# Retimed attention output accumulation, first-group query loads and compression tail

A Trainium2 kernel in Tile, reviewed for correctness before it was run.

## The reference

~~~python
import math
import jax, jax.numpy as jnp
from jax import lax
import numpy as np
D_MODEL = 2048
BATCH = 1
SEQ = 512
DEPTH = 1
PLE_DIM = 256
MIX_WIDTH = D_MODEL
LRU_WIDTH = MIX_WIDTH // 2
LRU_BLOCKS = 16
LRU_BLOCK_DIM = LRU_WIDTH // LRU_BLOCKS
CONV_WIDTH = 4
LRU_C = 8.0
HEAD_DIM = 64
N_HEADS = (MIX_WIDTH - LRU_WIDTH) // HEAD_DIM
N_KV = 4
HEADS_PER_KV = N_HEADS // N_KV
KV_W = N_KV * HEAD_DIM
CMP_LEN = 32
CMP_STRIDE = 16
CMP_HIDDEN = 256
SEL_BLOCK = 64
N_SELECT = 16
N_LOCAL_FORCED = 2
WINDOW = 512
Q_BLOCK = 128
SEL_Q_CHUNK = 32
N_BUCKETS = 32
MAX_DISTANCE = 128
D_FF = 4 * D_MODEL
NORM_EPS = 1e-6
NEG_INF = -1e30
FORCE_SCORE = 1e4
IN_SIZES = (LRU_WIDTH, LRU_WIDTH, N_HEADS * HEAD_DIM, KV_W, KV_W, KV_W, KV_W, KV_W, KV_W, 3 * N_HEADS)
IN_DIM = sum(IN_SIZES)
SPLIT_POINTS = tuple(int(v) for v in np.cumsum(IN_SIZES)[:-1])
kernel_name = "hymba_rglru_nsa_hybrid_layer"
def rms_norm(x, g):
    xf = x.astype(jnp.float32)
    y = xf * lax.rsqrt(jnp.mean(xf * xf, axis=-1, keepdims=True) + NORM_EPS)
    return (y * g.astype(jnp.float32)).astype(x.dtype)
def rel_bucket(dist):
    n = jnp.maximum(dist, 0)
    max_exact = N_BUCKETS // 2
    nf = jnp.maximum(n, 1).astype(jnp.float32)
    large = max_exact + (jnp.log(nf / max_exact) / math.log(MAX_DISTANCE / max_exact)
                         * (N_BUCKETS - max_exact)).astype(jnp.int32)
    large = jnp.minimum(large, N_BUCKETS - 1)
    return jnp.where(n < max_exact, n, large)
def rglru_mixer(u, gate_in, conv_w, conv_b, wa, ba, wx, bx, lam):
    B, S = u.shape[0], u.shape[1]
    up = jnp.pad(u, ((0, 0), (CONV_WIDTH - 1, 0), (0, 0)))
    xc = conv_b + sum(up[:, k:k + S] * conv_w[k] for k in range(CONV_WIDTH))
    xb = xc.reshape(B, S, LRU_BLOCKS, LRU_BLOCK_DIM)
    r = jax.nn.sigmoid(jnp.einsum('bsni,nij->bsnj', xb, wa) + ba).reshape(B, S, LRU_WIDTH)
    ig = jax.nn.sigmoid(jnp.einsum('bsni,nij->bsnj', xb, wx) + bx).reshape(B, S, LRU_WIDTH)
    log_a = -LRU_C * r.astype(jnp.float32) * jax.nn.softplus(-lam.astype(jnp.float32))
    a = jnp.exp(log_a)
    b = jnp.sqrt(-jnp.expm1(2.0 * log_a)) * (ig * xc).astype(jnp.float32)
    def combine(left, right):
        a1, b1 = left
        a2, b2 = right
        return a1 * a2, a2 * b1 + b2
    _, h = lax.associative_scan(combine, (a, b), axis=1)
    return h.astype(u.dtype) * jax.nn.gelu(gate_in)
def nsa_mixer(q, k_c, v_c, k_s, v_s, k_w, v_w, gates,
              pe_k, w1_k, w2_k, pe_v, w1_v, w2_v, rel_bias):
    B, S = q.shape[0], q.shape[1]
    G, R, dk = N_KV, HEADS_PER_KV, HEAD_DIM
    q = q.reshape(B, S, G, R, dk)
    k_c, v_c, k_s, v_s, k_w, v_w = [t.reshape(B, S, G, dk) for t in (k_c, v_c, k_s, v_s, k_w, v_w)]
    scale = dk ** -0.5
    pos = jnp.arange(S, dtype=jnp.int32)
    bias_tab = rel_bias.astype(jnp.float32).reshape(N_BUCKETS, G, R)
    n_cmp = (S - CMP_LEN) // CMP_STRIDE + 1
    cmp_idx = np.arange(n_cmp)[:, None] * CMP_STRIDE + np.arange(CMP_LEN)[None, :]
    def compress(t, pe, w1, w2):
        blk = t[:, cmp_idx] + pe[:, None, :]
        blk = blk.transpose(0, 1, 3, 2, 4).reshape(B, n_cmp, G, CMP_LEN * dk)
        return jax.nn.gelu(blk @ w1) @ w2
    kc = compress(k_c, pe_k, w1_k, w2_k)
    vc = compress(v_c, pe_v, w1_v, w2_v)
    cmp_end = jnp.asarray(np.arange(n_cmp) * CMP_STRIDE + CMP_LEN - 1, dtype=jnp.int32)
    dist_c = pos[:, None] - cmp_end[None, :]
    valid_c = dist_c >= 0
    bias_c = bias_tab[rel_bucket(dist_c)].transpose(2, 3, 0, 1)
    s_c = jnp.einsum('bsgrd,bngd->bgrsn', q, kc).astype(jnp.float32) * scale + bias_c
    s_c = jnp.where(valid_c, s_c, NEG_INF)
    any_c = (pos >= CMP_LEN - 1)[:, None]
    p_c = jax.nn.softmax(s_c, axis=-1) * any_c
    o_c = jnp.einsum('bgrsn,bngd->bsgrd', p_c.astype(vc.dtype), vc)
    n_sel = S // SEL_BLOCK
    ratio_sel = SEL_BLOCK // CMP_STRIDE
    ratio_cmp = CMP_LEN // CMP_STRIDE
    jj_np = np.arange(n_sel)[:, None, None]
    ci = ratio_sel * jj_np + np.arange(ratio_sel)[None, :, None] - np.arange(ratio_cmp)[None, None, :]
    jb = np.broadcast_to(jj_np, ci.shape)
    ok = (ci >= 0) & (ci < n_cmp)
    M = np.zeros((n_cmp, n_sel), np.float32)
    np.add.at(M, (ci[ok], jb[ok]), 1.0)
    imp = jnp.einsum('bgrsn,nj->bgsj', p_c, jnp.asarray(M))
    jj = jnp.arange(n_sel, dtype=jnp.int32)
    dblk = (pos // SEL_BLOCK)[:, None] - jj[None, :]
    forced = (jj[None, :] == 0) | ((dblk >= 0) & (dblk < N_LOCAL_FORCED))
    causal_blk = dblk >= 0
    imp = jnp.where(forced, FORCE_SCORE, jnp.where(causal_blk, imp, -FORCE_SCORE))
    n_top = min(N_SELECT, n_sel)
    _, sel_idx = lax.top_k(imp, n_top)
    kb = k_s.reshape(B, n_sel, SEL_BLOCK, G, dk).transpose(0, 3, 1, 2, 4)
    vb = v_s.reshape(B, n_sel, SEL_BLOCK, G, dk).transpose(0, 3, 1, 2, 4)
    n_ch = S // SEL_Q_CHUNK
    q_ch = q.reshape(B, n_ch, SEL_Q_CHUNK, G, R, dk).transpose(1, 0, 2, 3, 4, 5)
    idx_ch = sel_idx.reshape(B, G, n_ch, SEL_Q_CHUNK, n_top).transpose(2, 0, 1, 3, 4)
    pos_ch = pos.reshape(n_ch, SEL_Q_CHUNK)
    b_ar = jnp.arange(B)[:, None, None]
    g_ar = jnp.arange(G)[None, :, None]
    g_ar4 = jnp.arange(G)[None, :, None, None]
    n_keys = n_top * SEL_BLOCK
    in_blk = jnp.arange(SEL_BLOCK, dtype=jnp.int32)
    def sel_chunk(args):
        qc, ic, tc = args
        flat = ic.reshape(B, G, SEL_Q_CHUNK * n_top)
        ks = kb[b_ar, g_ar, flat].reshape(B, G, SEL_Q_CHUNK, n_keys, dk)
        vs = vb[b_ar, g_ar, flat].reshape(B, G, SEL_Q_CHUNK, n_keys, dk)
        kpos = (ic[..., None] * SEL_BLOCK + in_blk).reshape(B, G, SEL_Q_CHUNK, n_keys)
        dist = tc[None, None, :, None] - kpos
        bias = bias_tab[rel_bucket(dist), g_ar4].transpose(0, 1, 4, 2, 3)
        s = jnp.einsum('bqgrd,bgqkd->bgrqk', qc, ks).astype(jnp.float32) * scale + bias
        s = jnp.where((dist >= 0)[:, :, None], s, NEG_INF)
        pr = jax.nn.softmax(s, axis=-1)
        return jnp.einsum('bgrqk,bgqkd->bqgrd', pr.astype(vs.dtype), vs)
    o_s = lax.map(sel_chunk, (q_ch, idx_ch, pos_ch))
    o_s = o_s.transpose(1, 0, 2, 3, 4, 5).reshape(B, S, G, R, dk)
    n_qb = S // Q_BLOCK
    band = Q_BLOCK + WINDOW
    kw_pad = jnp.pad(k_w, ((0, 0), (WINDOW, 0), (0, 0), (0, 0)))
    vw_pad = jnp.pad(v_w, ((0, 0), (WINDOW, 0), (0, 0), (0, 0)))
    kj = jnp.arange(band, dtype=jnp.int32)[None, :]
    dist_w = WINDOW + jnp.arange(Q_BLOCK, dtype=jnp.int32)[:, None] - kj
    band_ok = (dist_w >= 0) & (dist_w < WINDOW)
    bias_w = bias_tab[rel_bucket(dist_w)].transpose(2, 3, 0, 1)
    q_blk = q.reshape(B, n_qb, Q_BLOCK, G, R, dk).transpose(1, 0, 2, 3, 4, 5)
    starts = jnp.arange(n_qb, dtype=jnp.int32) * Q_BLOCK
    def win_block(args):
        qb, st = args
        kw = lax.dynamic_slice_in_dim(kw_pad, st, band, axis=1)
        vw = lax.dynamic_slice_in_dim(vw_pad, st, band, axis=1)
        ok_w = band_ok & (st - WINDOW + kj >= 0)
        s = jnp.einsum('bqgrd,bkgd->bgrqk', qb, kw).astype(jnp.float32) * scale + bias_w
        s = jnp.where(ok_w, s, NEG_INF)
        pr = jax.nn.softmax(s, axis=-1)
        return jnp.einsum('bgrqk,bkgd->bqgrd', pr.astype(vw.dtype), vw)
    o_w = lax.map(win_block, (q_blk, starts))
    o_w = o_w.transpose(1, 0, 2, 3, 4, 5).reshape(B, S, G, R, dk)
    gt = jax.nn.sigmoid(gates).reshape(B, S, G, R, 3)
    o = gt[..., 0:1] * o_c + gt[..., 1:2] * o_s + gt[..., 2:3] * o_w
    return o.reshape(B, S, N_HEADS * dk)
def setup_inputs(seed: int = 0) -> dict:
    key = jax.random.key(seed)
    ks = jax.random.split(key, 32)
    f32 = jnp.float32
    def nrm(k, shape, scale):
        return jax.random.normal(k, shape, f32) * scale
    def gain(k, shape):
        return 1.0 + 0.05 * jax.random.normal(k, shape, f32)
    a0 = jax.random.uniform(ks[10], (DEPTH, LRU_WIDTH), f32, 0.9, 0.999)
    return {
        "x": nrm(ks[0], (BATCH, SEQ, D_MODEL), 1.0),
        "p": nrm(ks[1], (DEPTH, BATCH, SEQ, PLE_DIM), 1.0),
        "norm_mix_pre": gain(ks[2], (DEPTH, D_MODEL)),
        "norm_mix_post": gain(ks[3], (DEPTH, D_MODEL)),
        "norm_mlp_pre": gain(ks[4], (DEPTH, D_MODEL)),
        "norm_mlp_post": gain(ks[5], (DEPTH, D_MODEL)),
        "w_in": nrm(ks[6], (DEPTH, D_MODEL, IN_DIM), D_MODEL ** -0.5),
        "conv_w": nrm(ks[7], (DEPTH, CONV_WIDTH, LRU_WIDTH), CONV_WIDTH ** -0.5),
        "conv_b": nrm(ks[8], (DEPTH, LRU_WIDTH), 0.02),
        "lru_wa": nrm(ks[9], (DEPTH, LRU_BLOCKS, LRU_BLOCK_DIM, LRU_BLOCK_DIM), LRU_BLOCK_DIM ** -0.5),
        "lru_ba": nrm(ks[11], (DEPTH, LRU_BLOCKS, LRU_BLOCK_DIM), 0.02),
        "lru_wx": nrm(ks[12], (DEPTH, LRU_BLOCKS, LRU_BLOCK_DIM, LRU_BLOCK_DIM), LRU_BLOCK_DIM ** -0.5),
        "lru_bx": nrm(ks[13], (DEPTH, LRU_BLOCKS, LRU_BLOCK_DIM), 0.02),
        "lru_lambda": jnp.log(a0 / (1.0 - a0)),
        "cmp_pe_k": nrm(ks[14], (DEPTH, CMP_LEN, HEAD_DIM), 0.1),
        "cmp_w1_k": nrm(ks[15], (DEPTH, CMP_LEN * HEAD_DIM, CMP_HIDDEN), (CMP_LEN * HEAD_DIM) ** -0.5),
        "cmp_w2_k": nrm(ks[16], (DEPTH, CMP_HIDDEN, HEAD_DIM), CMP_HIDDEN ** -0.5),
        "cmp_pe_v": nrm(ks[17], (DEPTH, CMP_LEN, HEAD_DIM), 0.1),
        "cmp_w1_v": nrm(ks[18], (DEPTH, CMP_LEN * HEAD_DIM, CMP_HIDDEN), (CMP_LEN * HEAD_DIM) ** -0.5),
        "cmp_w2_v": nrm(ks[19], (DEPTH, CMP_HIDDEN, HEAD_DIM), CMP_HIDDEN ** -0.5),
        "rel_bias": nrm(ks[20], (N_BUCKETS, N_HEADS), 0.1),
        "gnorm_lru": gain(ks[21], (DEPTH, LRU_WIDTH)),
        "gnorm_nsa": gain(ks[22], (DEPTH, N_HEADS * HEAD_DIM)),
        "w_out": nrm(ks[23], (DEPTH, MIX_WIDTH, D_MODEL), MIX_WIDTH ** -0.5),
        "mlp_w1": nrm(ks[24], (DEPTH, D_MODEL, D_FF), D_MODEL ** -0.5),
        "mlp_w2": nrm(ks[25], (DEPTH, D_FF, D_MODEL), D_FF ** -0.5),
        "ple_gate": nrm(ks[26], (DEPTH, D_MODEL, D_MODEL), D_MODEL ** -0.5),
        "ple_proj": nrm(ks[27], (DEPTH, PLE_DIM, D_MODEL), PLE_DIM ** -0.5),
    }
def reference(x, p, norm_mix_pre, norm_mix_post, norm_mlp_pre, norm_mlp_post, w_in,
              conv_w, conv_b, lru_wa, lru_ba, lru_wx, lru_bx, lru_lambda,
              cmp_pe_k, cmp_w1_k, cmp_w2_k, cmp_pe_v, cmp_w1_v, cmp_w2_v, rel_bias,
              gnorm_lru, gnorm_nsa, w_out, mlp_w1, mlp_w2, ple_gate, ple_proj):
    h = x
    for i in range(DEPTH):
        a = rms_norm(h, norm_mix_pre[i])
        z = a @ w_in[i]
        u, g_lru, q, kc, vc, ksel, vsel, kw, vw, gts = jnp.split(z, SPLIT_POINTS, axis=-1)
        y_lru = rglru_mixer(u, g_lru, conv_w[i], conv_b[i], lru_wa[i], lru_ba[i],
                            lru_wx[i], lru_bx[i], lru_lambda[i])
        y_nsa = nsa_mixer(q, kc, vc, ksel, vsel, kw, vw, gts,
                          cmp_pe_k[i], cmp_w1_k[i], cmp_w2_k[i],
                          cmp_pe_v[i], cmp_w1_v[i], cmp_w2_v[i], rel_bias)
        y = jnp.concatenate([rms_norm(y_lru, gnorm_lru[i]), rms_norm(y_nsa, gnorm_nsa[i])], axis=-1)
        h = h + rms_norm(y @ w_out[i], norm_mix_post[i])
        f = jnp.square(jax.nn.relu(rms_norm(h, norm_mlp_pre[i]) @ mlp_w1[i])) @ mlp_w2[i]
        h = h + rms_norm(f, norm_mlp_post[i])
        h = h + jax.nn.sigmoid(h @ ple_gate[i]) * (p[i] @ ple_proj[i])
    return h
_drawn_inputs = setup_inputs
def setup_inputs(seed=0):
    import zlib
    import numpy as np
    out = dict(_drawn_inputs(seed))
    spreads = {}
    factors = {'lru_ba': 24.023, 'lru_bx': 8.0, 'cmp_pe_k': 5.738}
    for name, (base, spread) in spreads.items():
        noise = np.random.default_rng([zlib.crc32(name.encode()), seed]).standard_normal(out[name].shape)
        drawn = base * np.exp(spread * noise) if base else spread * noise
        out[name] = __import__('jax').numpy.asarray(drawn.astype(out[name].dtype))
    for name, factor in factors.items():
        out[name] = (out[name] * factor).astype(out[name].dtype)
    return out
~~~

## The kernel before

This version passed the check below.

Parts that the change does not touch are left out, as marked.

~~~python
import math
from contextlib import ExitStack
import numpy as np
import concourse.bass as bass
import concourse.tile as tile
from concourse import mybir
F32 = mybir.dt.float32
F32R = mybir.dt.float32r
AF = mybir.ActivationFunctionType
ALU = mybir.AluOpType
AX = mybir.AxisListType
P = 128
S = 512
D = 2048
KT = D // P
DFF = 8192
LW = 1024
NH = 16
NG = 4
R = 4
HD = 64
NB = 4
NCMP = 31
NBUCK = 32
NEG = -1e30
EPS = 1e-6
FC = 16
NCHUNK = DFF // P // FC
FW = 10
F1, F2 = -48, -3
NTAB = 1039
H = S // 2
PRIO = 20000
HT = (1.75, 2.75, 4, 4.25, 4.75, 8.5, 10.75, 12.25)
HB = (0, 0.5, 0.75, 1, 2)
HB1 = (0, 0.75, 1, 1.25, 2)
RMT = 16.5
WO = (-12, -7.75, -6.75, -5.75)
NPL = 12
CU = (-6, -4.75, -3.5, -2.25, -1, -0.5, 0.25, 0.75, 4.25, 4.75, 5.25, 5.75, 7, 7.5, 8, 8.5)
CL = (-10, -7.5, -5, -2.75, 0.25, 0.75, 1.75, 5.25)
G6 = (-7, -6)
G4 = 21
LT = (0, 1, 2, 2.75, 3, 4.5, 5, 5.5, 6, 6, 6.75, 8, 8.5, 9.5, 10.5)
PA = (-12, -11, -10, -9, -8, -6)
S4 = 4.5
SX = 8.0
WSA = (-3.5, -2.25, -0.75)
GA = (-11, -10, -5, -4, -0.25, 0.75, 1.75, 2.75, 3.75, 4.75, 6, 6.5, 5.75, 7.75, 8.75, 9.25)
GV = (8.75, 9.75, 10.75)
GQ = (-9.5, -9.25, -9, -8.75)
HA = (-5, 6.5, 7, 12, 17.5, 18.5)
HSC = (0, 2, 4, 4)
HBI = (1, 3, 5, 5)
HEX = (2, 4, 6, 6)
HTU = (9.5, 10.5, 11.5, 12.5, 13.5)
HHI = (10.5, 11.5, 11.5, 13.5, 14.5)
HLO = (11.0, 12.0, 13.0, 14.0, 15.0)
HPV = (12.5, 13.5, 14.5, 15.5, 16.5)
HSQ = (19.5, 20.5)
PMX = (21, 23.5, 36.25, 40.25, 44.25, 48.25, 46.25)
YS = (18.25, 0.5)
GS = ()
SG = -2
SH = 0.25
GD = 5
GP = (7,)
GH = 6
GL = 11
GO = (-9, -8, -7, -6, -4.5, -3)
GG = (11, 13)
GX = (9, 11.5, 20, 22, 24, 26, 28)
RO0 = 0.75
RO1 = 0.75
RF0 = 0.75
RF1 = 0.75
GT8 = (1.75, 2.75, 4, 4.25, 5.25, 8.5, 10.5, 12.25)
SF = 0.7
PMG = (25.5, 28)
PLE1 = 4
BK = -0.5
XQ = -3.75
GT = -3.75
SB = 32
PP0 = 12
FW1 = 8
GTT = 3
X0 = 6
X1 = 2.5
XS = 0.45
# ... lines 91 to 95 left out
BMM = (2, 3)
BO = (0,)
BS = (4, 5)
BT = (6, 7, 1)
GE = 8
GE0 = 8
J0 = 2
RATE = 0.165
HS = 6.75
TURNS = ((0, 0), (0, 1), (1, 0), (1, 1), (0, 2))
HL = 5
AHEAD = HL - 1
ORDER = (1, 2, 6, 7, 5, 4, 3)
NAME = {1: "11", 2: "12", 6: "s2", 7: "21", 5: "s1", 3: "s2", 4: "22"}
GC1 = 0.7978845608028654 * 0.044715
GC0 = 0.7978845608028654
V_MIXPRE, V_MIXPOST, V_MLPPRE, V_MLPPOST = 0, 16, 32, 48
V_GLRU, V_GNSA, V_CW, V_CB, V_BA, V_BX, V_LAM = 64, 72, 80, 112, 120, 128, 136
V_N = 144
RIGHT = "right"
# ... lines 116 to 125 left out
class Build:
    def __init__(self, tc, ctx, A, out):
        self.tc, self.nc, self.ctx, self.A, self.out = tc, tc.nc, ctx, A, out
        self.T, self.hooks, self.strips, self.wait, self.hl, self.cur = {}, {}, [], [], {}, []
        self.now = None
    def pool(self, name, bufs=1, side=None, space=None, ctx=None):
        kw = {"reuse_waits": "tile"}
        if side is not None:
            kw["side"] = side
        if space is not None:
            kw["space"] = space
        if space == bass.MemoryType.DRAM:
            del kw["reuse_waits"]
        return (ctx or self.ctx).enter_context(self.tc.tile_pool(name=name, bufs=bufs, **kw))
    def split(self, hi, lo, src, gain=None, eng=None):
        nc = self.nc
        if gain is None:
            nc.scalar.activation(hi, src, AF.Copy)
            (eng or nc.vector).tensor_tensor(lo, src, f32(hi), op=ALU.subtract)
# ... lines 145 to 147 left out
    def mm3(self, ps, whi, wlo, ahi, alo, start, stop):
        mm = self.nc.tensor.matmul
        mm(ps, whi, ahi, start=start, stop=False)
        mm(ps, whi, alo, start=False, stop=False)
        mm(ps, wlo, ahi, start=False, stop=stop)
    def at(self, j, fn, *a):
        key = math.floor(4 * j + 0.5)
        assert self.now is None or key > self.now, (key, self.now)
        self.hooks.setdefault(key, []).append((fn, a))
    def fire(self, key):
        self.now = key
        for fn, a in self.hooks.pop(key, []):
            fn(*a)
    def flush(self):
        for w in self.wait:
            w[1](*w[2:])
        self.wait = []
    def go(self):
        n = len(self.strips)
        j = min(self.hooks) // 4
        while j < n or self.wait or self.hooks:
            self.T["j"] = j
            self.fire(4 * j)
            if 0 <= j + AHEAD < n:
                s = self.strips[j + AHEAD]
                hi = self.wp.tile([P, 512], F32R, tag="shi", name="shi", bufs=HL)
                lo = self.wp.tile([P, 512], F32R, tag="slo", name="slo", bufs=HL)
                self.split(hi, lo, s.src(), eng=s.lo)
                self.hl[j + AHEAD] = (hi, lo)
            for _ in range(2):
                if self.wait and self.wait[0][0] in self.T:
                    w = self.wait.pop(0)
                    w[1](*w[2:])
            for k in range(4):
                if k:
                    self.fire(4 * j + k)
                if 0 <= j < n:
                    self.strips[j].mm(j, k)
            self.hl.pop(j, None)
            j += 1
    def raw_tile(self):
        return self.wp.tile([P, 1024], F32, tag="raw", name="raw", bufs=5)
    def sum_tile(self, name="wsum"):
        return self.wp.tile([P, 1024], F32, tag="wsum", name=name, bufs=3)
    def bank(self, tag="mm"):
# ... lines 193 to 195 left out
        return self.ps.tile([P, S], F32, tag=f"b{b}", name="ps_" + tag, bufs=1)
# ... lines 197 to 203 left out
    def unit_x(self, shape=(P, 2, 2, H)):
        return self.T["cx"].tile(list(shape), F32R, tag="cx", name="cx", bufs=14)
    def unit_y(self, shape=(P, 2, 2, H)):
        return self.T["cy"].tile(list(shape), F32R, tag="cy", name="cy", bufs=10)
    def z_tile(self, name="z"):
        return self.T["zp"].tile([P, 2, S], F32, tag="z", name=name, bufs=self.T["zb"])
    def add_plain(self, base, src, acts, evict, cond, offs=(-7, -6, -5, -4)):
        q, st = {}, {}
        n = len(src)
        def load(i, c):
            q[i, c] = self.z_tile("zw").rearrange("p a n -> p (a n)") if n == 2 and c and cond == "Rm" else self.raw_tile()
            self.nc.sync.dma_start(q[i, c], src[i][:, c * 1024:(c + 1) * 1024])
        def mms(j, i, s, k):
            if i not in st:
                st[i] = self.bank()
            hi, lo = self.hl[j]
            u = acts[4 * s + k]
            self.mm3(st[i], hi[:, k * P:(k + 1) * P], lo[:, k * P:(k + 1) * P], u[:, 0], u[:, 1],
                     s + k == 0, s == 3 and k == 3)
        def mm(i, s):
            def f(j, k):
# ... lines 225 to 228 left out
                else:
                    mms(j, i, s, k)
                if s == 3 and k == 3:
                    self.wait.append((cond, evict, i, st[i], st))
            return f
# ... lines 234 to 239 left out
    def add_col(self, src, units, evict, lead=FW, extra=(), cond="zp"):
# ... lines 241 to 245 left out
        def mm(s):
            def f(j, k):
                if s + k == 0:
                    st.append(self.bank())
                hi, lo = self.hl[j]
                u = units[4 * s + k]
                self.mm3(st[0], hi[:, k * P:(k + 1) * P], lo[:, k * P:(k + 1) * P], u[:, 0], u[:, 1],
                         s + k == 0, s == n - 1 and k == 3)
                if s == n - 1 and k == 3:
                    self.wait.append((cond, evict, st[0]))
            return f
# ... lines 257 to 266 left out
    def sums(self, q, n, which):
# ... lines 268 to 280 left out
        else:
            g.tensor_tensor(q["s2"], q["12"], q["s2"], op=ALU.subtract)
    def add_pair(self, n, q, units, sink, last=False, lo=lambda p: None, extra=()):
        st = {}
        extra = list(extra)
        nk = n // 512
        def mm(p, s):
            def f(j, k):
                if s == 0 and k == 0:
                    if not self.cur:
                        self.cur = [self.bank().rearrange("p (a n) -> p a n", a=2)]
                    self.cur.append(("sn", sink, p, self.cur[0][:, len(self.cur) - 1, :], st))
                hi, lo = self.hl[j]
                u = units[p][2 * s + k // 2]
                self.mm3(self.cur[-1][3], hi[:, k * P:(k + 1) * P], lo[:, k * P:(k + 1) * P], u[:, k % 2, 0, :],
                         u[:, k % 2, 1, :], s + k == 0, s == nk - 1 and k == 3)
                if s == nk - 1 and k == 3 and (len(self.cur) == 3 or last and p == ORDER[-1]):
                    self.wait += self.cur[1:]
                    self.cur = []
            return f
        for p in ORDER:
            for s in range(nk):
                self.strips.append(Strip(lambda p=p, s=s: q[NAME[p]][:, s * 512:(s + 1) * 512], mm(p, s), lo(p)))
                if s == nk - 1 and extra:
                    x = extra.pop(0)
                    if x:
                        self.strips.append(x)
        self.strips.extend(extra)
    def pair_a(self, b, src, m, units, sink, last=False, first=False, offs=None, lo=lambda p: None, extra=()):
        q = {}
        for nm, o in zip(("11", "12", "21", "22"), offs or PA):
            self.at(b + (o // 2 if first else o), self.load_a, q, src, m, nm)
        for o, which in zip(WSA, (1, 2, 3)):
            self.at(b + o, self.sums, q, 1024, which)
        self.at(b + (SX if extra else S4), self.sums, q, 1024, 4)
        self.add_pair(1024, q, units, sink, last, lo, extra)
    def open_z(self, zb):
        T = self.T
# ... lines 319 to 324 left out
    def snap(self, st, nm):
        st[nm] = self.T["sn"].tile([P, H], F32, tag="sn" + nm, name="sn" + nm, bufs=1)
        return st[nm]
    def z_evict(self, p, ps, st, z=None):
        v = self.nc.vector
        if p == 1:
            st["z"] = z if z is not None else self.z_tile()
        z1, z2 = st["z"][:, 0, :], st["z"][:, 1, :]
        if p == 1:
# ... lines 334 to 386 left out
    def prep_a(self, ua, p, inside=False, lo=None):
        Y = [(self.y[i], self.y[4 + i]) for i in range(4)]
# ... lines 389 to 405 left out
    def rms_a(self, accs, n, name):
# ... lines 407 to 412 left out
        sm = self.cp.tile([P, 6, NB], F32, tag="rsm" + name, name="rsm" + name)
# ... lines 414 to 422 left out
    def rms_b(self, name):
# ... lines 424 to 432 left out
        rb = self.rl if name == "l" else self.cp.tile([P, S], F32, tag="rb", name="rb" + name, bufs=1)
# ... lines 434 to 437 left out
    def run(self):
# ... lines 439 to 441 left out
        self.vec = cp.tile([P, V_N], F32, name="vec")
        self.ident = cp.tile([P, P], F32, name="ident")
        self.ones = cp.tile([P, 1], F32, name="ones")
        nc.vector.memset(self.ones, 1.0)
        self.scrap = cp.tile([P, 1], F32, name="scrap")
        self.msum = cp.tile([P, S], F32, name="msum")
# ... lines 448 to 451 left out
        for nm, shape in (("bv_d", [NH, NTAB]), ("z_d", [4, P, S]), ("y1_d", [KT, P, S]), ("h1_d", [KT, P, S]),
                          ("f_d", [DFF // P, P, S]), ("pp_d", [KT, P, S])):
            setattr(self, nm, dp.tile(shape, F32, name=nm))
        self.vv_d = dp.tile([NB, P, 8, P], F32, name="vv_d")
        self.q_d = dp.tile([NH, P, S], F32, name="q_d")
        self.k_d = dp.tile([2, NG, P, S], F32, name="k_d")
# ... lines 458 to 465 left out
    def open_cy(self, un=0):
        T = self.T
# ... lines 468 to 472 left out
    def open_y(self):
        T = self.T
# ... lines 475 to 477 left out
    def y_tile(self, m, dt=F32):
        return self.T["y"].tile([P, 2, S], dt, tag=f"y{m}", name=f"y{m}", bufs=1)
    def y_row(self, k):
        return self.y[k // 2][:, k % 2]
    def front(self):
        nc, A, T, at = self.nc, self.A, self.T, self.at
        v, g, act, pe = nc.vector, nc.gpsimd, nc.scalar, nc.tensor
        V = self.vec
# ... lines 486 to 491 left out
        gw = T["x2"].tile([P, KT, P], F32R, name="gw")
# ... lines 493 to 512 left out
        def x_square(k):
            sq = self.msum if k == 0 else T["x2"].tile([P, S], F32, tag="sq", name="sq", bufs=3)
# ... lines 515 to 519 left out
        def v_mm(j, q):
# ... lines 521 to 527 left out
            pe.matmul(vps[q], u[:, 0, t], lo, start=False, stop=False)
            pe.matmul(vps[q], u[:, 1, t], hi, start=False, stop=j == KT - 1)
            if q == 3:
                for x in range(2):
# ... lines 532 to 536 left out
        def v_evict(t):
            o = self.T["zp"].tile([P, 8, P], F32R, tag="z", name="vvo", bufs=self.T["zb"])
# ... lines 539 to 547 left out
        def gate_t():
            pt = self.bank("t")
            for t in range(NB):
                pe.transpose(pt[:, t * P:(t + 1) * P], T["gt"][:, t * P:(t + 1) * P], self.ident)
# ... lines 552 to 557 left out
        self.msk = self.cp.tile([P, NB], F32, name="msk")
# ... lines 559 to 578 left out
        def post_prep():
# ... lines 580 to 582 left out
            self.rl = keep.tile([P, S], F32, name="rl")
            self.vct = keep.tile([P, NG, HD], F32, name="vct")
            self.kcT = keep.tile([P, NG, NCMP], F32, name="kcT")
            self.gate = keep.tile([P, NB, 48], F32, name="gate")
            self.gatec = keep.tile([P, NB, NH], F32, name="gatec")
# ... lines 588 to 623 left out
        def proj(nm, r, st):
            def f(ps):
                if r == 0:
                    st.append(self.z_tile())
                z = st[0][:, r]
                v.tensor_tensor(rev(z) if nm in mt and nm[0] == "q" else z, ps, T["Ra"], op=ALU.mult)
                if r and nm in mt and nm[0] in "qk" and nm != "kc":
                    at(self.now / 4 + 0.25, split_qk, nm, st[0])
                elif r and nm in mt:
                    self.store(self.z_d[zr[nm]:zr[nm] + 2].rearrange("a p n -> p a n"), st[0])
                elif r:
# ... lines 635 to 655 left out
    def bias_load(self, o):
        nc, A = self.nc, self.A
        n = min(S, NTAB - S * o)
        t = self.T["oh", o] = self.T["bp"].tile([P, 528], F32, tag="oh", name="oh", bufs=3)
# ... lines 660 to 662 left out
    def bias_table(self, o):
        nc = self.nc
        n = min(S, NTAB - S * o)
        t = self.T["oh", o]
        ps = self.bank("s")
        nc.tensor.matmul(ps[:NH, :n], t[:NBUCK + 1, 512:512 + NH], t[:NBUCK + 1, :n], start=True, stop=True)
        nc.scalar.activation(t[:NH, :n], ps[:NH, :n], AF.Copy, scale=-1.0)
        self.store(self.bv_d[:, S * o:S * o + n], t[:NH, :n])
# ... lines 671 to 673 left out
    def softplus(self):
        nc = self.nc
        sp = self.T["x2"].tile([P, 8, 8], F32, name="spt")
# ... lines 677 to 691 left out
        self.sp8 = self.cp.tile([P, 2, 8], F32, name="sp8")
# ... lines 693 to 696 left out
    def lru_tile(self, i, j):
# ... lines 698 to 700 left out
        def tl(nm, shape=(P, S)):
            t[nm] = self.lp.tile(list(shape), F32, tag=nm, name="l_" + nm, bufs=1)
# ... lines 703 to 728 left out
        def p5():
            wh, wl, xh, xl = (t[nm].bitcast(F32R) for nm in ("wh", "wl", "xh", "xl"))
            for x in range(2):
                t["pg", x] = self.bank("s")
                self.mm3(t["pg", x], wh[:, x], wl[:, x], xh, xl, True, True)
        def a6():
            for x, (nm, bo) in enumerate((("r", V_BA), ("ig", V_BX))):
# ... lines 736 to 758 left out
        def g13():
# ... lines 760 to 764 left out
            self.split(u[:, 0], u[:, 1], h, gain=col(V_GLRU))
        for o, fn in zip(LT, (g1, v2, a3, g2, v4, p5, a6, a7, b7, g7, v8, a9, v10, a12, g13)):
            self.at(j + o, fn)
    def open_compress(self):
        nc, A, T = self.nc, self.A, self.T
        T["kctx"] = ExitStack()
        kp = self.kp = self.pool("cmp", side=RIGHT, ctx=T["kctx"])
        self.w2k = kp.tile([P, 2, P], F32, name="w2k")
        nc.sync.dma_start(self.w2k, A["cmp_w2_k"])
        self.w2v = kp.tile([P, 2, HD], F32, name="w2v")
        nc.sync.dma_start(self.w2v, A["cmp_w2_v"])
        self.pe = kp.tile([P, 2, 16], F32, name="pe")
# ... lines 777 to 779 left out
    def compress(self, kv, b):
        nc, A, at = self.nc, self.A, self.at
        v, act, pe = nc.vector, nc.scalar, nc.tensor
        N = NG * NCMP
# ... lines 784 to 787 left out
        def load_z():
            ck = T["ck"] = self.kp.tile([P, NG, S], F32, tag="ck", name="ck", bufs=1)
# ... lines 790 to 792 left out
        def block(i):
            bh, bl = (self.kp.tile([P, 4, NG, NCMP], F32R, tag=x, name=x, bufs=2) for x in ("bh", "bl"))
# ... lines 795 to 801 left out
        def mm(s):
            def f(j, k):
                if k % 2:
                    return
                if s + k == 0:
                    T["ph"] = self.bank("s")
                hi, lo = self.hl[j]
                bh, bl = bb[s // 2]
                x = (2 * s + k // 2) % 4
                lh, ll = bh[:, x].rearrange("p g n -> p (g n)"), bl[:, x].rearrange("p g n -> p (g n)")
                sl = slice(k * P, k * P + 256)
                o = T["ph"][:N, :256]
                pe.matmul(o, lh, hi[:, sl], start=s + k == 0, stop=False)
                pe.matmul(o, lh, lo[:, sl], start=False, stop=False)
                pe.matmul(o, ll, hi[:, sl], start=False, stop=s == 7 and k == 2)
            return f
        def gelu():
            t = T["t"] = self.sum_tile("cz")
            z, z2 = t[:N, :256], t[:N, 256:512]
# ... lines 821 to 826 left out
            v.scalar_tensor_tensor(z, z2, 1.0, z, op0=ALU.add, op1=ALU.mult)
        def turn():
            pt = self.bank("t")
            for c in range(2):
                pe.transpose(pt[:, c * N:(c + 1) * N], T["t"][:N, c * P:(c + 1) * P], self.ident[:N, :N])
            if kv:
                hv = T["hv"] = self.sum_tile("hv").rearrange("p (c g r n) -> p c g r n", c=2, g=NG, r=R)
                v.memset(hv[:, :, :, :, NCMP:], 0.0)
                ptv = pt[:, :2 * N].rearrange("p (c g n) -> p c g n", c=2, g=NG)
                for r in range(R):
                    v.tensor_copy(hv[:, :, :, r, :NCMP], ptv)
            else:
                v.tensor_copy(T["t"][:, 512:512 + 2 * N], pt[:, :2 * N])
        def second():
            if kv:
                pv = self.bank("t")
                for g in range(NG):
                    for c in range(2):
                        pe.matmul(pv[:, g * HD:(g + 1) * HD], T["hv"][:, c, g].rearrange("p r n -> p (r n)"),
                                  self.w2v[:, c, :], start=c == 0, stop=c == 1)
                v.tensor_copy(self.vct.rearrange("p g n -> p (g n)"), pv[:, :NG * HD])
            else:
                pk = self.bank("t")
                hk = T["t"][:, 512:]
                for c in range(2):
                    pe.matmul(pk[:, :N], self.w2k[:, c, :], hk[:, c * N:(c + 1) * N], start=c == 0, stop=c == 1)
                v.tensor_copy(self.kcT.rearrange("p g n -> p (g n)"), pk[:, :N])
        for i in range(4):
            at(b + 4 * i - 8, load, i)
            at(b + 4 * i - 2, block, i)
        at(b - 5, load_z)
        for o, fn in zip((17, 19, 21), (gelu, turn, second)):
            at(b + o, fn)
        return [Strip(lambda s=s: q[s // 2][:, (s % 2) * 512:(s % 2 + 1) * 512], mm(s)) for s in range(8)]
    def mid(self):
        nc, A, T, at = self.nc, self.A, self.T, self.at
        v, g, act = nc.vector, nc.gpsimd, nc.scalar
        b2 = len(self.strips)
        b3 = b2 + 32
        def y1_out(m):
            def f(ps):
                if m % 2 == 0:
                    T["y1z"] = self.z_tile()
                v.tensor_tensor(T["y1z"][:, m % 2], ps, T["Rl"], op=ALU.mult)
                if m % 2:
                    self.store(self.y1_d[m - 1:m + 1].rearrange("a p n -> p a n"), T["y1z"])
            return f
        def switch():
            T["cyctx"].close()
            self.use_banks(mm=BMM, o=BO, s=BS, t=BT)
        def switch2():
            self.open_z(1)
            T["alctx"] = ExitStack()
            self.al = self.pool("al", ctx=T["alctx"])
            T["arctx"] = ExitStack()
            self.ar = self.pool("ar", side=RIGHT, ctx=T["arctx"])
            self.attn_const()
        at(b2, switch)
        at(b2 + 1.25, switch2)
        for m in range(KT):
            self.add_col(A["w_out"][m][:, :1024], T["u1"], y1_out(m), FW1)
        T["u2"] = u2 = []
# ... lines 889 to 913 left out
        def load_yl(m):
            yl[m] = self.yl.tile([P, 2, S], F32, tag="yl", name="yl", bufs=2)
# ... lines 916 to 933 left out
    def attn_const(self):
        nc = self.nc
        self.kcd = self.ar.tile([P, 2, R, P], F32R, name="kcd")
        nc.vector.memset(f32(self.kcd), 0.0)
        self.vcb = self.ar.tile([P, R, P], F32R, name="vcb")
        nc.vector.memset(f32(self.vcb), 0.0)
    def attention(self, j0, rate):
        todo = []
        self.T["osq"] = []
        for g in range(NG):
            self.group(g, 11 + 4 * HS * g, lambda s, fn: todo.append((s, len(todo), fn)))
        for s, _, fn in sorted(todo, key=lambda x: x[:2]):
            self.at(j0 + rate * s, fn)
        self.at(j0 + rate * max(x[0] for x in todo) + BK, lambda: self.use_banks(mm=(0, 1, 2, 3, 4, 5), t=(6, 7)))
    def group(self, g, B, add):
        nc, T = self.nc, self.T
        v, po, act, pe = nc.vector, nc.gpsimd, nc.scalar, nc.tensor
        mm = pe.matmul
        al, ar = self.al_tile, self.ar_tile
# ... lines 953 to 965 left out
        def load_v(n):
            ks = slice(n, NB, 2) if n == 1 else slice(n, n + 1)
            w = t["vv", n] = ar(f"vv{n}", (P, 2 if n == 1 else 1, 2, P), F32R)
            nc.sync.dma_start(f32(w), self.vv_d[ks, :, 2 * g:2 * g + 2].rearrange("t p b d -> p t b d"))
        def load_q(h):
            Q[h] = al("q", dt=F32R, bufs=5)
            nc.sync.dma_start(f32(Q[h]), self.q_d[4 * g + h])
# ... lines 973 to 979 left out
        def vc_hi():
            for r in range(R):
                act.activation(self.vcb[rows[r], r, :HD], self.vct[rows[r], g, :], AF.Copy)
        def vc_lo():
            for r in range(R):
                v.tensor_tensor(self.vcb[rows[r], r, HD:], self.vct[rows[r], g, :], f32(self.vcb[rows[r], r, :HD]),
                                op=ALU.subtract)
        def c_score():
            psc = t["psc"] = self.bank("t")
            for r in range(R):
                mm(psc, self.kcd[:, 0, r, :], Q[r], start=r == 0, stop=False)
                mm(psc, self.kcd[:, 1, r, :], Q[r], start=False, stop=r == R - 1)
        def c_bias():
            v.tensor_tensor(t["tcb"], t["psc"], t["tcb"], op=ALU.add)
        def c_turn():
            pt = t["pt"] = self.bank("t")
            for x in range(NB):
                pe.transpose(pt[:, x * P:(x + 1) * P], t["tcb"][:, x * P:(x + 1) * P], self.ident)
# ... lines 998 to 1000 left out
            t["pc"] = ar("tcb").rearrange("p (c n) -> p c n", n=32)
            v.tensor_reduce(cs[:, 0, :], v3, axis=AX.X, op=ALU.min)
            v.tensor_tensor(t["pc"], v3, cs[:, 0, :].unsqueeze(2).to_broadcast([P, 16, 32]), op=ALU.subtract)
        def c_exp():
            act.activation(t["pc"], t["pc"], AF.Exp, scale=-1.0)
        def c_sum():
            cs = t["cs"][:, 1, :]
            v.reduce_sum(cs, t["pc"], axis=AX.X)
            v.reciprocal(cs, cs)
            c1 = cs.rearrange("p (t r) -> p t r", r=R)
            v.tensor_tensor(c1, c1, self.gatec[:, :, 4 * g:4 * g + 4], op=ALU.mult)
        def c_norm():
            po.tensor_tensor(t["pc"], t["pc"], t["cs"][:, 1, :].unsqueeze(2).to_broadcast([P, 16, 32]), op=ALU.mult)
        def c_back():
            t["pb"] = self.bank("t")
            pcf = t["pc"].rearrange("p c n -> p (c n)")
            for x in range(NB):
                pe.transpose(t["pb"][:, x * P:(x + 1) * P], pcf[:, x * P:(x + 1) * P], self.ident)
        def c_hi():
            t["pch"], t["pcl"] = al("pch", dt=F32R), al("pcl", dt=F32R)
            act.activation(t["pch"], t["pb"], AF.Copy)
        def c_lo():
            v.tensor_tensor(t["pcl"], t["pb"], f32(t["pch"]), op=ALU.subtract)
        for o, fn in zip(GA, (load, load_cmp, kc_hi, kc_lo, c_score, c_bias, c_turn, c_min, c_exp, c_sum,
                              vc_hi, vc_lo, c_norm, c_back, c_hi, c_lo)):
            add(B + o, fn)
        for n in range(3):
            add(B + GV[n], lambda n=n: load_v(n))
        for r in range(R):
            o = GQ[r]
            add(B + o, lambda r=r: load_q(r))
            self.head(g, r, B + HS * r, add, t, Q)
    def al_tile(self, tag, shape=(P, S), dt=F32, bufs=1):
        return self.al.tile(list(shape), dt, tag=tag, name="al_" + tag, bufs=bufs)
    def ar_tile(self, tag, shape=(P, S), dt=F32, bufs=1):
        return self.ar.tile(list(shape), dt, tag=tag, name="ar_" + tag, bufs=bufs)
    def head(self, g, r, B, add, t, Q):
        nc, T = self.nc, self.T
        v, pool, act, pe = nc.vector, nc.gpsimd, nc.scalar, nc.tensor
        mm = pe.matmul
        al, ar = self.al_tile, self.ar_tile
        h = 4 * g + r
        PP, X, st = {}, {}, {}
        def load_tb():
            X["tb"] = al("tb", bufs=2)
            nc.sync.dma_start(X["tb"], self.bias_ap(h, 0, 1, P))
        def score(qt):
            if qt == 0:
                st["mn"], st["sm"] = (ar("st" + x, (P, NB, 2), bufs=3) for x in "ms")
            n = S - qt * P
            lq = Q[r][:, qt * P:(qt + 1) * P]
            if qt >= 2:
                ps = self.bank("s")
                o = ps[:, :2 * n].rearrange("p (b n) -> p b n", b=2)
                mm(o, lq, t["kh"][:, :, :n], start=True, stop=False)
                mm(o, lq, t["kl"][:, :, :n], start=False, stop=True)
                X["s", qt] = [o[:, b, :] for b in range(2)]
            else:
                X["s", qt] = []
                for b in range(2):
                    ps = self.bank("s")
                    mm(ps[:, :n], lq, t["kh"][:, b, :n], start=True, stop=False)
                    mm(ps[:, :n], lq, t["kl"][:, b, :n], start=False, stop=True)
                    X["s", qt].append(ps[:, :n])
        def bias(qt):
# ... lines 1066 to 1076 left out
            v.tensor_tensor(st["sm"], st["sm"], self.gate[:, :, 3 * h + 1:3 * h + 3], op=ALU.mult)
        def norm():
            for b in range(2):
                for qt in range(NB):
                    pool.tensor_scalar(PP[qt, b], PP[qt, b], st["sm"][:, qt, b:b + 1], 1.0, op0=ALU.mult, op1=ALU.mult)
        def turn(x):
            b, kt = TURNS[x]
            pt = X["pt", x] = self.bank("t")
            if kt == 2:
                for y in range(4):
                    pe.transpose(pt[:, y * P:(y + 1) * P], PP[y % 2, y // 2][:, 2 * P:3 * P], self.ident)
                return
            for qt in range(NB - kt):
                pe.transpose(pt[:, qt * P:(qt + 1) * P], PP[qt, b][:, kt * P:(kt + 1) * P], self.ident)
            if kt == 1:
                pe.transpose(pt[:, 3 * P:], PP[0, b][:, 3 * P:], self.ident)
        def hi(x):
            b, kt = TURNS[x]
            pt = X["pt", x]
            if kt == 1:
                X["p3", b] = al("p3", (P, P), bufs=2)
                act.activation(X["p3", b], pt[:, 3 * P:], AF.Copy)
            n = S - (kt % 2) * P
            X["hl", x] = al("ph", dt=F32R, bufs=3)[:, :n], al("pl", dt=F32R, bufs=3)[:, :n]
            act.activation(X["hl", x][0], pt[:, :n], AF.Copy)
        def lo(x):
            a, b = X["hl", x]
            v.tensor_tensor(b, X["pt", x][:, :S - (TURNS[x][1] % 2) * P], f32(a), op=ALU.subtract)
        def pv(x):
            b, kt = TURNS[x]
            po, vv = X["po"], t["vv", kt]
            for y in X["hl", x]:
                if kt == 2:
                    for c in range(2):
                        mm(po[:, :2 * P], vv[:, 0, c, :], y[:, 2 * P * c:2 * P * c + 2 * P], start=False,
                           stop=c == 1 and y is X["hl", x][1])
                else:
                    mm(po[:, :S - kt * P], vv[:, 0, b, :], y, start=False, stop=False)
            if kt == 1:
                mm(po[:, :P], f32(vv[:, 1, b, :]), X["p3", b], start=False, stop=False)
        def pv_c():
            X["po"] = self.bank("o")
            mm(X["po"], self.vcb[:, r, :], t["pch"], start=True, stop=False)
            mm(X["po"], self.vcb[:, r, :], t["pcl"], start=False, stop=False)
        e = r % 2
        mine, other = slice(64 * e, 64 * e + 64), slice(64 * (1 - e), 64 * (1 - e) + 64)
        i = 2 * g + r // 2
        def out_a():
            X["om"] = ar("om")
            act.activation(X["om"][mine], X["po"][other], AF.Copy)
        def out_b():
            if e == 0 and i == 6:
                T["o67"] = self.sum_tile("o67").rearrange("p (a n) -> p a n", a=2)
            if e == 0:
                T["ot"] = T["o67"][:, i - 6] if i >= 6 else ar("ot")
            v.tensor_tensor(rev(T["ot"][mine]), X["po"][mine], X["om"][mine], op=ALU.add)
        def square():
            X["sq"] = self.msum if i == 0 else self.sum_tile("sq")[:, :S] if i == 7 else ar("om")
            act.activation(X["sq"], T["ot"], AF.Square)
        def square_sum():
            o = T["ot"]
            if i < 6:
                u = self.unit_x((P, 2, S))
                T["u2"].append(u)
                self.split(u[:, 0], u[:, 1], o, gain=self.vec[:, V_GNSA + i:V_GNSA + i + 1])
            if i == 7:
                T["osq"].append(X["sq"])
            elif i:
                pool.tensor_tensor(self.msum, self.msum, X["sq"], op=ALU.add)
        for o, fn in zip(HA, (load_tb, total, norm, pv_c, out_a, out_b)):
            add(B + o, fn)
        for qt in range(NB):
            for o, fn in zip((HSC, HBI, HEX), (score, bias, exp)):
                add(B + o[qt], lambda fn=fn, qt=qt: fn(qt))
        for x in range(5):
            for o, fn in zip((HTU, HHI, HLO, HPV), (turn, hi, lo, pv)):
                add(B + o[x], lambda fn=fn, x=x: fn(x))
        if e:
            add(B + HSQ[0], square)
# ... lines 1156 to 1161 left out
    def add_ple(self, strips, cond):
# ... lines 1163 to 1168 left out
        def mm(i):
            ps = []
            def f(j, k):
                if k % 2 == 0:
                    ps.append(self.bank())
                hi, lo = self.hl[j]
                u = self.T["pu"]
                for x in range(2) if k % 2 == 0 else ():
# ... lines 1177 to 1190 left out
    def back(self):
        nc, A, T, at = self.nc, self.A, self.T, self.at
        v, g, act = nc.vector, nc.gpsimd, nc.scalar
        V = self.vec
# ... lines 1195 to 1206 left out
        def x_tile():
            return T["x2"].tile([P, 2, S], F32, tag="xt", name="xt", bufs=2)
# ... lines 1209 to 1250 left out
        def sink_a(m):
            def f(p, ps, st):
                z = self.z_evict(p, ps, st)
                if z is not None:
                    zf = z.rearrange("p a n -> p (a n)")
                    v.scalar_tensor_tensor(zf, zf, 0.0, zf, op0=ALU.max, op1=ALU.mult)
# ... lines 1257 to 1275 left out
        for i in range(KT // 2):
# ... lines 1277 to 1279 left out
            if i == 1:
                for a in range(2):
                    at(j + 0.5, h1_hi, 2 + a)
            for o, fn, k in zip(HB if i != 1 else HB1, (h1_a, h1_lo, h1_lo, h1_sq, h1_add), (i, 2 * i, 2 * i + 1, i, i)):
                at(j + o, fn, k)
            for a in range(2):
                at(j + GE, h1_e, 2 * i + a)
# ... lines 1287 to 1293 left out
        for m in range(NPL, DFF // P, 2):
            self.pair_a(b, A["mlp_w1"], m, ua, sink_a(m), offs=WO if m == NPL else None, last=m == DFF // P - 2)
            b += 14
        for p, j in zip(ORDER[2:4], PMG):
            at(bk + j, self.prep_g, p)
        for p, j in zip(ORDER, PMX):
            at(bk + j, self.prep_a, ua, p, True)
        at(bl + 20.5, open_fb)
        base = len(self.strips)
# ... lines 1303 to 1327 left out
        def add_full(c, m, lead):
# ... lines 1329 to 1333 left out
            def mm(s):
                def f(j, k):
                    if s + k == 0:
                        st.append(self.bank())
                    hi, lo = self.hl[j]
                    u = ub[c][4 * s + k]
                    self.mm3(st[0], hi[:, k * P:(k + 1) * P], lo[:, k * P:(k + 1) * P], u[:, 0], u[:, 1],
                             s + k == 0, s == 3 and k == 3)
                    if s == 3 and k == 3:
                        self.wait.append(("j", out_b, c, m, st[0]))
                return f
# ... lines 1345 to 1350 left out
        for c in range(NCHUNK):
# ... lines 1352 to 1360 left out
            for m in range(4 if c == 0 else 0, KT):
                add_full(c, m, 8 if c == 0 and m < 6 else FW)
        last = len(self.strips)
        ug = []
# ... lines 1365 to 1368 left out
        def fb_tile(name):
            return T["fb"].tile([P, 2, 2, S], F32, tag="fy", name=name, bufs=1)
# ... lines 1371 to 1403 left out
        def gate_out(m, ps):
            o, y = T["pp", m // 2][:, m % 2], xs(m)
            t = T["fb"].tile([P, S], F32, tag="t2", name="og", bufs=1)
# ... lines 1407 to 1412 left out
            if m == KT - 2:
                nc.sync.dma_start(self.out[:, m, :], o)
            elif m % 2 and m < KT - 1:
                self.store(self.out[:, m - 1:m + 1, :], T["pp", m // 2])
        at(last - 14, load_h, 0, 2)
# ... lines 1418 to 1423 left out
        for i in range(KT // 2):
            j = last + GT8[i]
            if i == 1:
                for a in range(2):
                    at(j + 0.5, h2_hi, 2 + a)
            for o, fn, k in zip((0, 0.5, 0.75) if i != 1 else (0, 0.75, 1), (h2_a, h2_lo, h2_lo), (i, 2 * i, 2 * i + 1)):
                at(j + o, fn, k)
        at(last + GT8[1] + 0.25, load_h, 4, 2)
        at(last + GT8[2] + 0.25, load_h, 6, 1)
# ... lines 1433 to 1455 left out
def layout(i):
    A = {}
# ... lines 1458 to 1501 left out
def build(nc, A):
    out = nc.dram_tensor("out_dram", (P, KT, S), F32, kind="ExternalOutput").ap()
    args = {n: nc.dram_tensor(f"in_{n}_dram", a.shape, mybir.dt.from_np(a.dtype), kind="ExternalInput").ap()
# ... lines 1505 to 1508 left out
def kernel(**inputs):
    import concourse.bacc as bacc
    from concourse.bass_utils import run_bass_kernel_spmd
    A = {n: np.ascontiguousarray(a) for n, a in layout({k: np.asarray(v) for k, v in inputs.items()}).items()}
# ... lines 1513 to 1518 left out
~~~

## The change

The change retunes the schedule around the attention phase. Each head's output bank is now opened by the first selected/window value product, and the compressed-branch product joins the accumulation half a unit later, so the PE does not wait on the compressed probabilities. The two evacuation steps of a head move closer to its last product, which frees the single output bank sooner. The first group's query loads are issued at the very start of attention, and the compression transpose and second matmul are placed later after the gelu.

~~~diff
--- before.py
+++ after.py
@@ -48,9 +48,9 @@
 WSA = (-3.5, -2.25, -0.75)
 GA = (-11, -10, -5, -4, -0.25, 0.75, 1.75, 2.75, 3.75, 4.75, 6, 6.5, 5.75, 7.75, 8.75, 9.25)
 GV = (8.75, 9.75, 10.75)
 GQ = (-9.5, -9.25, -9, -8.75)
-HA = (-5, 6.5, 7, 12, 17.5, 18.5)
+HA = (-5, 6.5, 7, 13.0, 17.25, 17.75)
 HSC = (0, 2, 4, 4)
 HBI = (1, 3, 5, 5)
 HEX = (2, 4, 6, 6)
 HTU = (9.5, 10.5, 11.5, 12.5, 13.5)
@@ -854,9 +854,9 @@
         for i in range(4):
             at(b + 4 * i - 8, load, i)
             at(b + 4 * i - 2, block, i)
         at(b - 5, load_z)
-        for o, fn in zip((17, 19, 21), (gelu, turn, second)):
+        for o, fn in zip((17, 20.25, 21.75), (gelu, turn, second)):
             at(b + o, fn)
         return [Strip(lambda s=s: q[s // 2][:, (s % 2) * 512:(s % 2 + 1) * 512], mm(s)) for s in range(8)]
     def mid(self):
         nc, A, T, at = self.nc, self.A, self.T, self.at
@@ -1027,9 +1027,9 @@
         for n in range(3):
             add(B + GV[n], lambda n=n: load_v(n))
         for r in range(R):
             o = GQ[r]
-            add(B + o, lambda r=r: load_q(r))
+            add(B + o if g else -0.1, lambda r=r: load_q(r))
             self.head(g, r, B + HS * r, add, t, Q)
     def al_tile(self, tag, shape=(P, S), dt=F32, bufs=1):
         return self.al.tile(list(shape), dt, tag=tag, name="al_" + tag, bufs=bufs)
     def ar_tile(self, tag, shape=(P, S), dt=F32, bufs=1):
@@ -1103,21 +1103,22 @@
             a, b = X["hl", x]
             v.tensor_tensor(b, X["pt", x][:, :S - (TURNS[x][1] % 2) * P], f32(a), op=ALU.subtract)
         def pv(x):
             b, kt = TURNS[x]
+            if x == 0:
+                X["po"] = self.bank("o")
             po, vv = X["po"], t["vv", kt]
             for y in X["hl", x]:
                 if kt == 2:
                     for c in range(2):
                         mm(po[:, :2 * P], vv[:, 0, c, :], y[:, 2 * P * c:2 * P * c + 2 * P], start=False,
                            stop=c == 1 and y is X["hl", x][1])
                 else:
-                    mm(po[:, :S - kt * P], vv[:, 0, b, :], y, start=False, stop=False)
+                    mm(po[:, :S - kt * P], vv[:, 0, b, :], y, start=x == 0 and y is X["hl", x][0], stop=False)
             if kt == 1:
                 mm(po[:, :P], f32(vv[:, 1, b, :]), X["p3", b], start=False, stop=False)
         def pv_c():
-            X["po"] = self.bank("o")
-            mm(X["po"], self.vcb[:, r, :], t["pch"], start=True, stop=False)
+            mm(X["po"], self.vcb[:, r, :], t["pch"], start=False, stop=False)
             mm(X["po"], self.vcb[:, r, :], t["pcl"], start=False, stop=False)
         e = r % 2
         mine, other = slice(64 * e, 64 * e + 64), slice(64 * (1 - e), 64 * (1 - e) + 64)
         i = 2 * g + r // 2
~~~

## The check

The check is the build for the chip, then a run in the instruction-level simulator with its race detector on. The run must end, and the outputs must be finite and agree with the reference within bounds. The ways it can end:

A. it passes
B. a data race: two accesses to the same memory (SBUF, PSUM or DRAM) that nothing orders, a PSUM bank conflict among them
C. a semaphore race: a wait that different increments can meet, or an increment or clear that is not ordered with a wait and can change what the wait sees
D. deadlock or hang: instructions wait on each other for ever, whether the build finds the cycle, the simulator stops, or the run times out
E. NaN or inf turns up in an output or on the way
F. wrong values: finite, but they differ from the reference by more than the check allows
G. a read of memory that was never written or still holds another tile's data, or an access out of bounds
H. the build refuses the kernel: no space, an operand or instruction that the hardware rules do not allow, or a check of the builder such as low-precision accumulation
I. the chip stops the program with an error

## The review, before the run

**Accumulation group in `po`.** `pv(0)` runs at 12.5. It takes the bank and issues `start=True` on its first operand only, since `y is X["hl", x][0]` compares the very tuple element being iterated. `TURNS[0]` is `(0, 0)`, so that matmul covers all 512 columns and, with `vv[:, 0, b, :]`, all 128 output partitions. Everything later is `start=False`. `pv_c` at 13.0 finds `X["po"]` set. Products 1 to 4 follow at 13.5 to 16.5, and the stop stays on `x == 4`. Safe.

**Single "o" bank.** `out_a`/`out_b` are now at 17.25/17.75, after `pv(4)` at 16.5. The next head opens the bank at 6.75 + 12.5 = 19.25. Safe.

**`om` and `ot`, one buffer each.**
- `out_b` at 17.75 precedes `square` at 19.5 and `square_sum` at 20.5.
- The next head's `out_a` is at 24.0 and its `out_b` at 24.5. Safe.

**Query loads.** The expression parses as `(B + o) if g else -0.1`. Four tiles fit in five `q` slots. With an integer `j0` the key is `floor(4*j0 - 0.066 + 0.5) = 4*j0`, the same key as group 0's `load` at s = 0. That is one key earlier than before. Low risk.

**Compression.** `turn` at 20.25 and `second` at 21.75 keep their order after `gelu`. `T["t"]` holds a `wsum` slot slightly longer. The pool's closing is in lines not shown, so a small risk remains.

**`pch`/`pcl`, one buffer each.** The last head of a group reads them at B + 20.25 + 13.0 = B + 33.25. The next group rewrites them at B + 27 + 8.75 = B + 35.75. Safe.

**`vcb`, the place that deserves the least trust.** This is one tile, made once in `attn_const` by `self.vcb = self.ar.tile(...)`. Every group rewrites it in place and it has no rotation.
- Its writers are `vc_hi` and `vc_lo`. By the `zip(GA, ...)` they sit at 6 and 6.5 of their group.
- Its last reader in a group is `pv_c`, through `self.vcb[:, r, :]`.
- Groups are `4*HS` = 27 apart, and head 3 starts 3 × 6.75 = 20.25 after its group.

| event | before | after |
|---|---|---|
| `pv_c` of head r=3, group g | B + 32.25 | B + 33.25 |
| `vc_hi` of group g+1 | B + 33.0 | B + 33.0 |
| `vc_lo` of group g+1 | B + 33.5 | B + 33.5 |

The old order read the tile 0.75 before it was overwritten. The new order reads it 0.25 after.

`attention` sorts `todo` by s and keys are monotone in s, so this is the order in which instructions are traced. For g = 0, s = 44.0 and 44.25 both give offset key 29 with an integer `j0`, and the list keeps `vc_hi` first. The same happens at 71/71.25 and 98/98.25.

Tile derives dependencies from program order. It therefore makes head 3's `pv_c` wait for the next group's `vc_hi`, correctly synchronised and with the wrong data. Heads 3, 7 and 11 multiply their own compressed probabilities by the next group's rounded `vct`, plus the old group's low residue in `[..., HD:]`. Group 3 has no successor and is spared.

No race, hang or uninitialised read follows, because every access is ordered and every byte is written and finite.

**Size of the error.** The compressed branch is one of three gated terms. In 3 of 16 heads its value vectors belong to another KV group, so that term is wrong by its own magnitude in 192 of 1024 NSA channels. `gnorm_nsa` and `w_out` then spread this over every output column. The hi/lo split arithmetic aims near fp32 accuracy, so an error of this size should not fit the bounds.

Chances: A 4%, B 1%, C 1%, D 3%, E 1%, F 86%, G 2%, H 2%, I 0%.

Forecast: F.

## The result

The version gave wrong values.

~~~text
output 0 (1, 512, 2048): relative error 1.648e-01 (under 2e-2 is asked for); farthest at (0, 48, 875): -0.7018104195594788 for -2.754232168197632
~~~

## Why

The fault is the fourth entry of `HA`, moved from 12 to 13.0. That entry is the slot of `pv_c` in each head. `pv_c` reads `self.vcb[:, r, :]`.

`vcb` is a single tile, made once in `attn_const`. `vc_hi` and `vc_lo` rewrite it in place for each group, at 6 and 6.5 after the group's base position B. Groups lie 4 × 6.75 = 27 apart, and head r = 3 starts at B + 20.25.

- Next group's `vc_hi`: B + 27 + 6 = B + 33.0.
- Next group's `vc_lo`: B + 33.5.
- `pv_c` of head 3, before the change: B + 20.25 + 12 = B + 32.25.
- `pv_c` of head 3, after the change: B + 20.25 + 13.0 = B + 33.25.

`attention` sorts `todo` by that number, so this is program order. With B = 11 for g = 0 the new sequence is `vc_hi` at 44.0, `pv_c` at 44.25, `vc_lo` at 44.5. The same happens at 71 and 98. The last group has no successor.

Tile derives its dependencies from program order, so `pv_c` correctly waits for the wrong write. Head 3 of groups 0, 1 and 2, that is heads 3, 7 and 11, multiplies its own `pch` and `pcl` by the next group's rounded `vct` in columns `:HD`. Columns `HD:` still hold the old group's residue. `out_a` and `out_b` add the two halves. Everything is finite, written and ordered, so only the comparison objects.

The message fits. The error is 1.648e-01 against a bound of 2e-2, a size to expect when one of three gated branches is wrong in three of sixteen heads. That is a rough judgement, not a calculation. The farthest row is query 48. There only compressed blocks 0 and 1 are valid (ends 31 and 47), so the compressed branch averages little.

No repair is shown. The smallest one, not run, is to set `HA[3]` to 12.75. `pv_c` must now stay after `pv(0)` at 12.5, which takes the bank and starts the group. It must not fall after 12.75, where B + 33.0 meets `vc_hi`. At exactly 12.75 the sort key's second element, `len(todo)`, puts the earlier group's `pv_c` first. A repair that does not lean on a tie, also not run, keeps 13.0 and moves `vc_hi` and `vc_lo` in `GA` from 6 and 6.5 to 6.5 and 7. `vc_hi` then stands at B + 33.5, and the group's own first `pv_c` at 13.0 still follows both. Either one restores the order and so cures the cause.

The other edits do not explain the error.
- The new `start` expression is true only for the first product of `pv(0)`, which covers the whole bank.
- `out_a` and `out_b` fall after `pv(4)` at 16.5 and before the next head's bank at 19.25.
- The query loads fill four of five `q` slots.
- `gelu`, `turn` and `second` keep their order.

No run isolates the `HA[3]` edit, and parts of the compression and pool code are left out. One test would help, not run. If `gatec` carries the reference's `any_c` (its lines are left out), rows 0 to 30 should be untouched, since the reference zeroes the compressed branch there.

## On a chip

It would do the same harm on a chip: the dependency tracking orders `pv_c` after the next group's `vc_hi`, so the product reads the wrong group's values there too, with no error raised. This rests on the order of the code; no chip run is shown.

## The review in hindsight

The review named the cause and chose the right letter. The deciding step was to treat `vcb` as a tile that "has no rotation" and compare its last reader in one group with its first writer in the next: "`pv_c` of head r=3, group g" at B + 33.25 against "`vc_hi` of group g+1" at B + 33.0. It compared these before and after the change, which showed that the order had flipped.

It also drew the right consequence. Tile takes dependencies from program order, so a flipped read and write yields synchronised wrong data, not a race. It did the same sum for `pch`/`pcl`, where 33.25 against 35.75 still holds, and so separated the broken buffer from a safe one. Its error estimate was qualitative, and that was enough for a bound of 2e-2. No real flaw shows in the steps that can be checked against the printed lines.

## What to carry to other kernels

When a retiming moves a reader later, list every tile it reads and find the next in-place write of each, across the loop boundary and not only within the same trip. Do this first for tiles allocated once and rewritten, because they have no second slot to absorb the move. Where dependencies come from program order, a read that slips past the next write is synchronised to the wrong data, and a race detector has nothing to report. Work the positions out for the last consumer of one trip against the first producer of the next.
